# A change to a kernel

A Trainium2 kernel in raw Bass. Each change is traced through the code before it is run; then its result is given, and at the end why.

## The inputs

From the reference program:

~~~python
D_MODEL = 1024
BATCH = 1
SEQ = 256
DEPTH = 2
CHUNK = 64
HEAD_DIM = 64
QBLOCK = 128
ROPE_THETA = 10000.0
EPS = 1e-6
NEG = -1e30
A_HEADS = 8
IDX_HEADS = 4
IDX_DIM = 64
IDX_TOPK_MAX = 256
B_HEADS = 8
B_PAST_CHUNKS = 8
B_REL_CLIP = 256
C_HEADS = 8
D_HEADS = 8
D_KV_HEADS = 2
D_GROUP = D_HEADS // D_KV_HEADS
D_WINDOW = 128
D_WINDOW_CHUNKS = -(-D_WINDOW // CHUNK)
D_FF = 2816
CONV_WIDTH = 3
N_EVEN = (DEPTH + 1) // 2
N_ODD = DEPTH // 2
EVEN_SPLITS = (A_HEADS * HEAD_DIM, A_HEADS * HEAD_DIM, A_HEADS * HEAD_DIM,
               IDX_HEADS * IDX_DIM, IDX_DIM, IDX_HEADS,
               B_HEADS * HEAD_DIM, B_HEADS * HEAD_DIM, B_HEADS * HEAD_DIM)
ODD_SPLITS = (C_HEADS * HEAD_DIM, C_HEADS * HEAD_DIM, C_HEADS * HEAD_DIM, C_HEADS,
              D_HEADS * HEAD_DIM, D_KV_HEADS * HEAD_DIM, D_KV_HEADS * HEAD_DIM)
EVEN_IN = sum(EVEN_SPLITS)
ODD_IN = sum(ODD_SPLITS)
EVEN_OUT = (A_HEADS + B_HEADS) * HEAD_DIM
DEPTH_2 = 1
CONV_CH = D_MODEL
CONV_K = 31
def setup_inputs(seed=0):
    out = dict(first_inputs(seed))
    for name, value in second_inputs(seed + 1).items():
        if name != "x":
            out[name + "_2"] = value
    return out
def setup_inputs(seed=0):
    import zlib
    import numpy as np
    out = dict(_drawn_inputs(seed))
    spreads = {}
    factors = {'sinks': 8.0,
     'conv_dw_b_2': 8.0,
     'conv_ln_g_2': 3.172,
     'conv_ln_b_2': 26.839,
     'delta_norm_g_2': 3.784,
     'g_pl_2': 23.722,
     'g_pl_proj_2': 9.739,
     'g_ffn_2': 2.715}
    for name, (base, spread) in spreads.items():
        noise = np.random.default_rng([zlib.crc32(name.encode()), seed]).standard_normal(out[name].shape)
        drawn = base * np.exp(spread * noise) if base else spread * noise
        out[name] = jnp.asarray(drawn.astype(out[name].dtype))
    for name, factor in factors.items():
        out[name] = (out[name] * factor).astype(out[name].dtype)
    return out
~~~

## The kernel

This version passes the check below. Parts that the changes do not touch are left out, as marked.

~~~python
from contextlib import ExitStack
import numpy as np
import concourse.bass as bass
from concourse import mybir
ALU = mybir.AluOpType
ACT = mybir.ActivationFunctionType
AX = mybir.AxisListType
F32 = mybir.dt.float32
F32R = mybir.dt.float32r
P = 128
TOK = 256
TT = TOK // P
D = 1024
KT = D // P
HD = 64
FF = 2816
FT = FF // P
# ... lines 18 to 40 left out
    for layer in range(2):
# ... lines 42 to 77 left out
HEADS = 8
LEVELS = [2, 4, 8, 16, 32, 64]
TICKS = 8
# ... lines 81 to 118 left out
        self.at, self.parts, self.n = {}, [], 0
    def add(self, name, a):
        a = np.ascontiguousarray(a, np.float32).reshape(P, -1)
        self.at[name] = (self.n, a.shape[1])
# ... lines 123 to 126 left out
def constants_1():
# ... lines 128 to 130 left out
    causal, window = [], []
# ... lines 132 to 152 left out
    both = lambda forward, backward: np.stack([forward, backward], 1).astype(np.float32)
# ... lines 154 to 164 left out
    for layer in range(2):
# ... lines 166 to 193 left out
    def one(self, key=0):
        self.values[key] = len(self.values) + 1
        return self.sem, 1
    def at(self, key=0):
        return self.sem, self.counted[key] if self.counted else 1
EVENTS = {
# ... lines 200 to 214 left out
    "copied": "a block that needs no rope is copied from its bank, (layer, b, t)",
    "block_turned": "a block is feature-major in its bank, (layer, b, t)",
    "turned_copied": "and copied to fm or fmi",
    "key_squares": "sum of squares of the centred keys, t",
    "key_rstd_ready": "their reciprocal deviations",
    "index_product": "queries times keys, u",
# ... lines 221 to 232 stand in the diff
    "exps": "exponentials and their sums, (layer, e)",
    "sink_started": "least logits minus the negative sinks of four heads, (layer, g)",
    "sinks_done": "the sinks' exponentials, (layer, g)",
    "probs_turned": "exponentials with the keys in the rows, in their bank, (layer, e)",
    "probs_copied": "and copied to probT",
    "values_done": "exponentials times values, (layer, e)",
    "mixed_made": "the same of four heads over the sums, token-major, (layer, g)",
# ... lines 240 to 301 left out
    "second_values": "the same times beta, (h, r)",
    "o_product": "outputs of both directions in bank 6, h",
    "o_squared": "sum of squares of the outputs, (h, t)",
    "o_rstd_ready": "their reciprocal deviations, h",
    "o_final": "outputs normalized and gated in xn, (h, t)",
    "glu_cleared": "zeros around glu's channels",
# ... lines 308 to 320 stand in the diff
    "conv_silu": "silu, doubled, q",
    "conv_high": "the same rounded into xhi",
    "conv_low": "the same's remainders in xlo",
    "conv_out_read": "product with the gate, of conv_out or delta_out, key of the slot",
    "mix_made": "sum of the two, q",
    "mix_high": "the same rounded into xhi",
# ... lines 327 to 352 left out
def heads(a, b):
# ... lines 354 to 380 left out
AB_SPINS = (10, 2)
# ... lines 382 to 388 stand in the diff
MIX_SLOTS = [("ab", -1, 0)] + [(slot[0], r, 2 * i) for r, slots in enumerate(ROUNDS) for i, slot in enumerate(slots)] \
# ... lines 390 to 417 left out
def tap_schedule():
    ready = {key[1]: r * TICKS + tick + 1 for key, r, tick in MIX_SLOTS if key[0] == "glu"}
# ... lines 420 to 427 left out
def build(nc, dram, counted, stop=None):
# ... lines 429 to 435 left out
    with ctx:
        S = {name: Event(ctx.enter_context(nc.semaphore(name)), counted.get(name)) for name in EVENTS}
# ... lines 438 to 445 left out
        def sb(name, shape, dt=F32, where=ctx):
            return where.enter_context(nc.sbuf_tensor(name, shape, dt))
# ... lines 448 to 456 left out
        ident = sb("ident", [P, P])[:, :]
        rows = sb("rows", [P, dram["rows"].shape[1]])
        sumsq = sb("sumsq", [P, TT])
        rstd = sb("rstd", [P, TT])
# ... lines 461 to 466 stand in the diff
        with ExitStack() as area:
# ... lines 468 to 474 left out
        with ExitStack() as area:
# ... lines 476 to 482 left out
            bias = sb("bias", [P, 8, 384], F32, area)
# ... lines 484 to 498 left out
            gate = sb("gate", [P, 4, TT * 8], F32, area)
            lowest = sb("lowest", [P, 2, 4, TT], F32, area)
            total = sb("total", [P, 2, 4, TT], F32, area)
# ... lines 502 to 507 stand in the diff
                cacc = sb("cacc", [P, KT, TOK], F32, convs)
# ... lines 509 to 517 left out
            decay = sb("decay", [P, TT, 16], F32, area)
# ... lines 519 to 544 left out
            o_rstd = sb("o_rstd", [P, TT], F32, area)
            glu_in = sb("glu_in", [P, 3, TOK + 30], F32, area)
# ... lines 547 to 552 stand in the diff
            hhi2 = sb("hhi2", [P, FT, TOK], F32R, area)
            hlo2 = sb("hlo2", [P, FT, TOK], F32R, area)
# ... lines 555 to 565 left out
        ps = ctx.enter_context(nc.psum_tensor("ps", [P, 8, 512], F32))
        block = ctx.enter_context(nc.Block())
        def C(name):
            if name in const1_at:
                a, n = const1_at[name]
                return cst1[:, a:a + n]
            a, n = const2_at[name]
            return cst2[:, a:a + n]
        def pair_of(name, r):
            return C(name)[:, r * P:(r + 1) * P]
# ... lines 576 to 587 left out
        row_at, r = {}, 0
# ... lines 589 to 609 left out
        def qk_of(kind, h, t):
# ... lines 611 to 616 left out
            return query, fm[rows_, {"A": 1, "B": 3, "C": 2}[kind], h // 2, 0:w]
        def v_of(kind, h, s):
            if kind == "D":
                return v1[:, s, (h // 4) * HD:(h // 4 + 1) * HD]
# ... lines 621 to 626 stand in the diff
            return [k for k, _ in dict(LAYERS)[layer]].index(key)
        def proj_bank(b, t):
# ... lines 629 to 655 left out
        def _(sp):
            sp.dma_start(ident, dram["ident"]).then_inc(ident_loaded, 16)
            for t in range(TT):
                sp.dma_start(x[:, t, 0:D], dram["x"][t * P:(t + 1) * P, :]).then_inc(x_loaded[t], 16)
                if t == 0:
                    sp.dma_start(gain[:, :], dram["gains"][0:1, :].broadcast_to([P, D])).then_inc(gain_0_loaded, 16)
# ... lines 662 to 670 left out
        def _(pool):
# ... lines 672 to 684 left out
            def deviation(k, t):
# ... lines 686 to 688 left out
                pool.tensor_tensor(rstd[:, t:t + 1], sumsq[:, t:t + 1], half_power[:, 0:1], ALU.pow).then_inc(*S["rstd_ready"].one((k, t)))
                if k == 4:
                    pool.wait_ge(*S["rstd_ready"].at((k, t)))
            def deviation_5(t):
# ... lines 693 to 696 left out
                rstd_of(rstd_5[:, c], sumsq_5[:, c], 1.0 / D, EPS).then_inc(*S["rstd_ready"].one((5, t)))
# ... lines 698 to 703 left out
            pool.dma_start(cst1[:, :], dram["consts1"]).then_inc(consts_loaded, 16)
            pool.dma_start(rows[:, :], dram["rows"].broadcast_to([P, rows.shape[1]])).then_inc(rows_loaded, 16)
            pool.wait_ge(*S["key_squares"].at(TT - 1))
            rstd_of(key_rstd[:, :], key_var[:, :], 1.0 / HD, EPS).then_inc(*S["key_rstd_ready"].one())
            pool.dma_start(bias[:, :, :], dram["rel"].rearrange("p (h c) -> p h c", h=8)).then_inc(bias_loaded, 16)
            pool.dma_start(par1[:, :], dram["params1"]).then_inc(params_loaded, 16)
            pool.wait_ge(bias_loaded, 16)
            pool.memset(bias[0:64, :, 64:128], MASKED / 8).then_inc(*S["bias_ready"].one(0))
            pool.memset(bias[0:64, :, P + 192:P + 256], MASKED / 8).then_inc(*S["bias_ready"].one(1))
            for k in range(1, 5):
# ... lines 714 to 725 stand in the diff
                if h >= HEADS:
                    return
                if i == 4:
                    pool.wait_ge(*S["qk_squared"].at((h, 3)))
                    for m in range(2):
                        by = 4.0 * (P if m == 0 else 1)
# ... lines 732 to 745 left out
            def split_half(n, half):
                if n in POOL_SLOTS:
                    pool.wait_ge(*S["weights_high"].at((n, half)))
                    c = slice(half * SLOT // 2, (half + 1) * SLOT // 2)
                    pool.tensor_tensor(wlo[:, n % RING, c], raw[:, n % RAW, c], whi[:, n % RING, c].bitcast(F32),
                                       ALU.subtract).then_inc(*S["pool_weights_low"].one((n, half)))
# ... lines 752 to 773 left out
            pool.dma_start(pl_gain[:, :], dram["gains"][NORMS:NORMS + 1, :].broadcast_to([P, D])).then_inc(p_loaded, 16)
# ... lines 775 to 781 left out
        def _(pe):
# ... lines 783 to 852 left out
            def index_scores(units):
                pe.wait_ge(*S["turned_copied"].at(("even", 0, 0)))
                pe.wait_ge(*S["turned_copied"].at(("even", 0, 1)))
                for u in units:
# ... lines 857 to 859 left out
                    r = slice(base(h), base(h) + HD)
# ... lines 861 to 877 stand in the diff
                    kind, h = head_of(layer, e)
# ... lines 879 to 891 left out
                if e is not None:
                    if e == 0:
                        for h in (6, 7):
                            pe.wait_ge(*(S["index_relu"] if layer == "even" else S["forget_bias"]).at(h))
# ... lines 896 to 912 left out
                bank = logit_bank(layer, s)
# ... lines 914 to 1019 left out
            def decay_sums():
                pe.wait_ge(consts2_loaded, 16)
                pe.wait_ge(*S["decay_ready"].at())
                for t in range(TT):
                    for r in range(2):
                        g = decay[:, t, r * 8:r * 8 + 8]
                        c = t * 16 + r * 8
# ... lines 1027 to 1032 stand in the diff
                if i == 3:
                    c = ORDINAL_OF_CONV[("qk", h)]
# ... lines 1035 to 1042 left out
                if i == 5:
# ... lines 1044 to 1051 left out
                    if h % 2 == 0:
                        c = ORDINAL_OF_CONV[("v", h // 2)]
                        pe.wait_ge(*S["conv_gated"].at(("v", h // 2)))
                        for m in range(2):
                            for t in range(TT):
                                last = nc.tensor.transpose(ps[:, 2, (2 * m + t) * P:(2 * m + t + 1) * P],
                                                           conv[:, c % 2, m, t * P:(t + 1) * P], ident)
                        last.then_inc(*S["v_turned"].one(h // 2))
# ... lines 1060 to 1071 stand in the diff
                                                qk_feat[:, 1, :], start=True, stop=True)
                    last.then_inc(*S["key_products"].one(h))
# ... lines 1074 to 1089 left out
            def level_step(h, i):
# ... lines 1091 to 1100 left out
                by = prod[:, i % 2, :, :] if i else inv
# ... lines 1102 to 1188 left out
            def conv_norm(i):
                if i == 0:
                    pe.wait_ge(*S["taps31"].at((KT - 1, 31)))
                    for j in range(KT):
                        last = nc.tensor.matmul(ps[:, 2, 0:TOK], C("mean").broadcast_to([P, P]), cacc[:, j, :], start=(j == 0), stop=(j == KT - 1))
                    last.then_inc(*S["conv_mean"].one())
                if i == 1:
                    for q in range(4):
                        pe.wait_ge(*S["conv_squared"].at(q))
                        for j in range(2):
                            last = nc.tensor.matmul(ps[:, 2, TOK:2 * TOK], C("mean").broadcast_to([P, P]),
# ... lines 1200 to 1202 left out
                if i == 2:
                    pe.wait_ge(*S["conv_rstd"].at())
# ... lines 1205 to 1211 stand in the diff
                    for i in range(4):
                        last = nc.tensor.transpose(ps[:, 4 + 2 * t + half, i * P:(i + 1) * P],
                                                   xn[:, t, (4 * half + i) * P:(4 * half + i + 1) * P], ident)
# ... lines 1215 to 1268 left out
            pe.wait_ge(ident_loaded, 16)
            for t in range(TT):
                turn_norm(0, t)
            for li, (layer, blocks) in enumerate(LAYERS):
                for at, place in enumerate(POSITIONS[layer]):
                    if place:
                        what, a, i = place
                        if what == "proj":
# ... lines 1277 to 1279 left out
                            if (layer, a, i) == ("odd", 0, 0):
# ... lines 1281 to 1283 left out
                    if place in TURNS[layer]:
# ... lines 1285 to 1290 stand in the diff
                up(li, 2 * li + 1)
# ... lines 1292 to 1347 left out
        def _(act):
            split_to = [0]
            def split(last):
                while split_to[0] <= min(last, len(plan) - 1):
# ... lines 1352 to 1355 left out
                    act.activation(used(whi, n), used(raw, n), ACT.Copy).then_inc(*S["weights_high"].one((n, 1)))
# ... lines 1357 to 1390 left out
            def norm_behind_out(k, last):
# ... lines 1392 to 1394 left out
                if k == 3:
                    act.dma_start(gain_5, dram["gains"][5:6, :].broadcast_to([P, D])).then_inc(gain_5_loaded, 16)
# ... lines 1397 to 1418 left out
            def round_turned(k, parts=((0, 0), (0, 1), (1, 0), (1, 1))):
                for t, half in parts:
                    act.wait_ge(*S["norm_turned"].at((k, t, half)))
                    act.activation(operand(k)[0][:, 4 * half:4 * half + 4, t * P:(t + 1) * P],
                                   ps[:, 4 + 2 * t + half, :].rearrange("p (i c) -> p i c", i=4), ACT.Copy,
                                   scale=par_at("delta_norm_g_2", 0) if k == "o" else 1.0)\
                        .then_inc(*S["norm_high"].one((k, t, half)))
            def copy_block(layer, blocks, b, t):
# ... lines 1427 to 1434 left out
                act.activation(dst, ps[:, proj_bank(b, t), :], ACT.Copy).then_inc(*S["copied"].one((layer, b, t)))
# ... lines 1436 to 1443 left out
            def index_relus(units):
                for u in units:
# ... lines 1446 to 1448 left out
                        act.wait_ge(*S["index_sum"].at(u - 2))
# ... lines 1450 to 1459 stand in the diff
                    act.wait_ge(*S["probs_turned"].at((layer, e)))
                    if e >= 2:
                        act.wait_ge(*S["values_done"].at((layer, e - 2)))
                    act.activation(probT[:, e % 2, :], ps[:, 6, 0:3 * P], ACT.Copy).then_inc(*S["probs_copied"].one((layer, e)))
                what, e = step_at(layer, s)
                if what == "head":
# ... lines 1466 to 1476 left out
                if what == "mixed":
                    kt = 2 * OUT_SLOT[e]
                    act.wait_ge(*S["mixed_turned"].at((layer, e)))
                    act.activation(mhi[:, kt:kt + 2, :], ps[:, logit_bank(layer, s), :].rearrange("p (m c) -> p m c", m=2),
                                   ACT.Copy).then_inc(*S["mixed_high"].one((layer, e)))
            def copy_early(li):
                for j in range(EARLY):
# ... lines 1484 to 1486 left out
                    act.activation(xn[:, 0, j * 512:(j + 1) * 512], ps[:, j, :], ACT.Copy).then_inc(*S["early_copied"].one((li, j)))
            def up(li):
                copy_early(li)
                act.wait_ge(params_loaded, 16)
                for j in range(FT + 2):
                    if j < FT:
# ... lines 1493 to 1497 left out
                        for m in range(2):
                            c = m * FT + j
                            act.activation(cv[:, j % 2, m, :], ps[:, up_bank(j), m * TOK:(m + 1) * TOK], ACT.Identity,
                                           bias=par_at(f"conv_b{li}", c), scale=par_at(f"conv_w{li}", 2 * 2 * FT + c))\
# ... lines 1502 to 1506 left out
                    if j >= 2:
                        i = j - 2
                        act.wait_ge(*S["hidden"].at((li, i)))
                        act.activation(hhi[:, i, :], hf[:, i % 2, :], ACT.Copy).then_inc(*S["hidden_high"].one((li, i)))
            def up2():
                copy_early(2)
                for j in range(FT + 1):
# ... lines 1514 to 1524 left out
                    if j >= 1:
                        i = j - 1
                        act.wait_ge(*S["hidden"].at((2, i)))
                        act.activation(hhi2[:, i, :], hf2[:, i % 2, :], ACT.Copy).then_inc(*S["hidden_high"].one((2, i)))
            def evacuate(key):
# ... lines 1530 to 1532 left out
                if key[0] in ("qk", "v"):
                    c = ORDINAL_OF_CONV[key]
                    for m in range(2):
# ... lines 1536 to 1538 left out
                        act.activation(conv[:, c % 2, m, :], src[:, m * TOK:(m + 1) * TOK], ACT.Copy,
                                       scale=par_at("taps5", 2 * 3 * HEADS + channel_tile(key, m)))\
                            .then_inc(*S["conv_begun"].one((key, m)))
                elif key[0] in ("glu", "z"):
# ... lines 1543 to 1547 left out
                    else:
                        act.activation(tanh[:, TANH_OF[key], :], src, ACT.Tanh, scale=0.5).then_inc(*S["tanh_made"].one(key))
# ... lines 1550 to 1552 left out
            def conv_tanh(key):
# ... lines 1554 to 1558 left out
                act.activation(tanh[:, TANH_OF[name], :].rearrange("p (m c) -> p m c", m=2), conv[:, c % 2, :, :], ACT.Tanh,
                               scale=0.5).then_inc(*S["tanh_made"].one(name))
            def prepare(h, i):
# ... lines 1562 to 1572 left out
                if i == 4:
                    act.wait_ge(*S["qk_rstd_ready"].at(h))
                    for y in range(4):
                        act.activation(qk_tok[:, h % 2, y // 2, y % 2, :], ps[:, 2, y * P:(y + 1) * P], ACT.Copy,
                                       scale=qk_rstd[:, y:y + 1]).then_inc(*S["qk_scaled"].one((h, y)))
# ... lines 1578 to 1590 left out
                if i == 6:
# ... lines 1592 to 1594 left out
                    for r in range(2):
                        act.activation(cross_ratio[:, r, :], ps[:, 2, (1 + r) * P:(2 + r) * P], ACT.Exp,
                                       bias=rest_sum[:, r, r * 8 + h:r * 8 + h + 1]).then_inc(*S["cross_ratio_made"].one((h, r)))
                    for y in range(4):
# ... lines 1599 to 1604 stand in the diff
                    act.activation(turned, ps[:, 5, :].rearrange("p (y c) -> p y c", y=4), ACT.Copy)\
                        .then_inc(*S["inverse_t"].one((h, 1)))
# ... lines 1607 to 1620 left out
            def level(h, i):
                if not 0 <= h < HEADS:
                    return
                if i == 0:
                    act.wait_ge(*S["triangle_made"].at(h))
                    act.activation(turned, upper[:, h % 2, :, :], ACT.Copy).then_inc(*S["upper_rounded"].one(h))
# ... lines 1627 to 1637 left out
            def chain(h, i):
                if not 0 <= h < HEADS:
                    return
                if i == 0:
# ... lines 1642 to 1644 left out
                    for r in range(2):
                        act.activation(values[:, first_tile(r), :], ps[:, 6, r * P:(r + 1) * P], ACT.Copy,
                                       scale=beta[:, r, r * 8 + h:r * 8 + h + 1]).then_inc(*S["first_values"].one((h, r)))
                if i == 1:
                    act.wait_ge(*S["second_solved"].at(h))
                    for r in range(2):
                        t = 1 - r
                        act.activation(values[:, second_tile(r), :], ps[:, 6, t * P:(t + 1) * P], ACT.Copy,
                                       scale=beta[:, t, r * 8 + h:r * 8 + h + 1]).then_inc(*S["second_values"].one((h, r)))
# ... lines 1654 to 1663 left out
            def conv_norm(i):
# ... lines 1665 to 1673 left out
                if 3 <= i < 7:
# ... lines 1675 to 1678 left out
                    for m in range(2):
                        j = 2 * q + m
                        act.activation(cacc[:, j, :], cacc[:, j, :], ACT.Identity, scale=half_g[:, j:j + 1],
                                       bias=par_at("conv_ln_b_2", j)).then_inc(*S["conv_affine"].one(j))
                    act.wait_ge(*S["conv_affine"].at(2 * q + 1))
                    act.activation(tanh[:, q % 2, :].rearrange("p (m c) -> p m c", m=2), cacc[:, 2 * q:2 * q + 2, :],
                                   ACT.Tanh, scale=0.5).then_inc(*S["conv_tanh"].one(q))
            def round_conv(q):
# ... lines 1687 to 1689 left out
                act.activation(xhi[:, 2 * q:2 * q + 2, :], cacc[:, 2 * q:2 * q + 2, :], ACT.Copy).then_inc(*S["conv_high"].one(q))
            def decay_logs():
                act.wait_ge(*S["ab_abs"].at())
                act.activation(ab[:, 2, :, 0:16], ab[:, 1, :, 0:16], ACT.Exp, scale=-1.0).then_inc(*S["act_step"].one(0))
                act.activation(neg_rate[:, :], row_at["a_log_2"], ACT.Exp).then_inc(*S["act_step"].one(1))
                act.wait_ge(*S["act_step"].at(0))
                act.activation(ab[:, 3, :, 0:16], ab[:, 2, :, 0:16], ACT.Ln, bias=1.0).then_inc(*S["ab_ln"].one())
                act.activation(ab[:, 3, :, 16:32], ab[:, 0, :, 16:32], ACT.Tanh, scale=0.5).then_inc(*S["beta_tanh"].one())
            first_norm()
            for li, (layer, blocks) in enumerate(LAYERS):
                for at, place in enumerate(POSITIONS[layer]):
# ... lines 1701 to 1713 left out
                    if place in TURNS[layer]:
                        copy_turned(layer, blocks, *TURNS[layer][place])
                    if layer == "even" and place in INDEX_AT:
# ... lines 1717 to 1722 stand in the diff
                norm_behind_down(2 * li + 2, slot_of[(f"down{li}", FT // 2 - 1)])
            for r in range(len(ROUNDS)):
# ... lines 1725 to 1730 stand in the diff
                    if r < HEADS and i == 3:
                        conv_tanh(("qk", r))
# ... lines 1733 to 1748 left out
            for q in range(4):
# ... lines 1750 to 1752 left out
                act.activation(zhi[:, 2 * q:2 * q + 2, :], gts[:, 0, 2 * q:2 * q + 2, :], ACT.Copy).then_inc(*S["mix_high"].one(q))
# ... lines 1754 to 1764 left out
            for b in range(2):
                split(slot_of[(("gate", b), 1)] + AHEAD)
                for t in range(TT):
                    act.wait_ge(*summed(slot_of[(("gate", b), 1)], t))
# ... lines 1769 to 1775 left out
        def _(dve):
# ... lines 1777 to 1789 left out
            def split_half(n, half):
                if n not in POOL_SLOTS:
                    dve.wait_ge(*S["weights_high"].at((n, half)))
                    c = slice(half * SLOT // 2, (half + 1) * SLOT // 2)
                    dve.tensor_tensor(wlo[:, n % RING, c], raw[:, n % RAW, c], whi[:, n % RING, c].bitcast(F32),
                                      ALU.subtract).then_inc(*S["weights_low"].one((n, half)))
                split_to[0] = n + 1
            def normalize(k, tiles=range(TT)):
# ... lines 1798 to 1803 left out
                for t in tiles:
                    dve.wait_ge(*S["rstd_ready"].at((k, t)))
                    for half in range(2):
                        c = slice(half * 512, (half + 1) * 512)
                        by = gain_5 if k == 5 else gain
# ... lines 1809 to 1866 left out
            def scale_x(t):
                dve.wait_ge(*S["rstd_ready"].at((4, t)))
# ... lines 1869 to 1926 left out
            def index_keys(t):
# ... lines 1928 to 1930 left out
                link(dve.scalar_tensor_tensor(ks[:, 0, t, :], ks[:, 1, t, :], key_rstd[:, t:t + 1],
                                              row_at["idx_k_ln_g"], ALU.mult, ALU.mult))
                link(dve.tensor_tensor(ks[:, 1, t, :], ks[:, 0, t, :], row_at["idx_k_ln_b"], ALU.add))
                rope(heads_of(ks[:, 1, t, :], 1), 1, t, [heads_of(dst[:, 256:320], 1), heads_of(dst[:, 320:384], 1)],
# ... lines 1935 to 1951 stand in the diff
            def index_sums(units):
# ... lines 1953 to 1973 left out
            def pick():
# ... lines 1975 to 1977 left out
            def divide(layer, g):
# ... lines 1979 to 1987 left out
                by = inverse[at].rearrange("p h t -> p t h").unsqueeze(3).broadcast_to([P, TT, 4, HD])
# ... lines 1989 to 1991 left out
            def attend(layer, s):
# ... lines 1993 to 1996 left out
                bank = logit_bank(layer, s)
                if what == "head":
# ... lines 1999 to 2008 left out
                    if kind == "D" and e % 4 == 3:
                        dve.wait_ge(*S["logits"].at((layer, e, TT - 1)))
                        sinks = nsink[:, 4 * (g % 2):4 * (g % 2) + 4].unsqueeze(2).broadcast_to([P, 4, TT])
                        dve.tensor_tensor(sunk[:, g % 2, :, :], lowest[:, g % 2, :, :], sinks, ALU.subtract)\
                            .then_inc(*S["sink_started"].one((layer, g)))
                if what == "mixed":
                    kt = 2 * OUT_SLOT[e]
                    dve.wait_ge(*S["mixed_high"].at((layer, e)))
                    dve.tensor_tensor(mlo[:, kt:kt + 2, :], ps[:, bank, :].rearrange("p (m c) -> p m c", m=2),
                                      mhi[:, kt:kt + 2, :].bitcast(F32), ALU.subtract).then_inc(*S["mixed_low"].one((layer, e)))
# ... lines 2019 to 2045 left out
            def up2():
                for j in range(FT + 1):
                    if j == 9:
                        dve.wait_ge(*S["p_high"].at())
                        dve.tensor_tensor(plo[:, :, :], ps[:, 4, :].rearrange("p (k c) -> p k c", k=2),
                                          phi[:, :, :].bitcast(F32), ALU.subtract).then_inc(*S["p_low"].one())
# ... lines 2052 to 2084 left out
            def decay_totals():
                dve.wait_ge(*S["decay_summed"].at())
                dve.tensor_copy(rest_sum[:, :, :], ps[:, 7, 32:64].rearrange("p (t c) -> p t c", t=2))
# ... lines 2088 to 2093 stand in the diff
                o = ORDINAL[key]
                src = ps[:, o % 2, :]
                if key[0] in ("qk", "v"):
                    c = ORDINAL_OF_CONV[key]
                    for k in ((0, 1), (3, 4))[part]:
                        d = k - 2
                        for m in range(2):
# ... lines 2101 to 2104 left out
                            to, of = (slice(-d, TOK), slice(0, TOK + d)) if d < 0 else (slice(0, TOK - d), slice(d, TOK))
# ... lines 2106 to 2146 left out
            def long_taps(tick, part):
                taps = TAPS.get(tick, [])
                for j, k in taps[part * len(taps) // 2:(part + 1) * len(taps) // 2]:
                    src = glu_in[:, j % 3, k:k + TOK]
                    sums = ps[:, 7, (k % 2) * TOK:(k % 2 + 1) * TOK]
# ... lines 2152 to 2158 left out
                    elif k == 1:
                        if j:
                            dve.wait_ge(*S["taps31"].at((j - 1, 31)))
                        dve.tensor_scalar(sums, src, w, None, ALU.mult).then_inc(*S["taps31"].one((j, k)))
# ... lines 2163 to 2202 left out
            def level_first(h, i):
# ... lines 2204 to 2207 left out
                if i == 7:
                    dve.wait_ge(*S["check_product"].at(h))
                    dve.scalar_tensor_tensor(prod[:, 1, :, :], ps[:, 4, :].rearrange("p (y c) -> p y c", y=4), -1.0,
                                             ident.unsqueeze(1).broadcast_to([P, 4, P]), ALU.mult, ALU.add).then_inc(*S["residual"].one(h))
# ... lines 2212 to 2240 left out
            def conv_norm(i):
                if i == 0:
                    dve.wait_ge(*S["conv_mean"].at())
                    mean = ps[:, 2, 0:TOK].unsqueeze(1).broadcast_to([P, KT, TOK])
                    dve.tensor_tensor(cacc[:, :, :], cacc[:, :, :], mean, ALU.subtract).then_inc(*S["conv_centered"].one())
# ... lines 2246 to 2255 left out
                    dve.scalar_tensor_tensor(at, tanh[:, q % 2, :].rearrange("p (m c) -> p m c", m=2), 1.0, at,
                                             ALU.add, ALU.mult).then_inc(*S["conv_silu"].one(q))
# ... lines 2258 to 2264 stand in the diff
                if i >= 6:
                    for q in range(2):
# ... lines 2267 to 2272 left out
            def low_conv(q):
                dve.wait_ge(*S["conv_high"].at(q))
                at = (slice(None), slice(2 * q, 2 * q + 2), slice(None))
                dve.tensor_tensor(xlo[at], cacc[at], xhi[at].bitcast(F32), ALU.subtract).then_inc(*S["conv_low"].one(q))
            first_norm()
            for li, (layer, blocks) in enumerate(LAYERS):
                for at, place in enumerate(POSITIONS[layer]):
# ... lines 2280 to 2285 stand in the diff
                            if i == 3 and blocks[a][0] in ROTATED:
                                rope_block(layer, blocks, a, 0)
# ... lines 2288 to 2293 left out
                    if layer == "even":
# ... lines 2295 to 2302 left out
                        if place in TOP_AT:
                            take_top(TOP_AT[place])
                        if place == ("proj", 6, 1):
                            pick()
                    else:
                        if place == ("proj", 1, 0):
# ... lines 2309 to 2315 stand in the diff
                norm_behind_out(2 * li + 1, slot_of[(f"{layer}_out", OUT_SLOT[3])])
# ... lines 2317 to 2320 left out
            for r in range(len(ROUNDS)):
                for i in range(TICKS):
                    if r == 0 and i == 2:
# ... lines 2324 to 2329 stand in the diff
                        prepare(r, i)
# ... lines 2331 to 2391 left out
def kernel(**inputs):
# ... lines 2393 to 2395 left out
    def make(counted):
        nc = bacc.Bacc("TRN2", target_bir_lowering=False, num_devices=1)
        dram = {name: nc.dram_tensor(f"in_{name}", a.shape, F32, kind="ExternalInput").ap() for name, a in data.items()}
        dram["out"] = nc.dram_tensor("out", [TOK, D], F32, kind="ExternalOutput").ap()
# ... lines 2400 to 2404 left out
~~~

## The check

Each version is built for the chip and then run in the instruction-level simulator with its race detector on. The run must end, and the outputs must be finite and agree with the reference within bounds. A version can fail by a data race, a semaphore race, a deadlock, NaN or inf, wrong values, a read of memory that it has not written, or a refusal by the build. The simulator fills memory that was never written with NaN and refuses most reads of bytes that still belong to an earlier tile.

## Change 1, to the kernel above

~~~diff
--- before.py
+++ after.py
@@ -221,12 +221,13 @@
     "index_relu": "relu of the product, u",
     "index_sum": "and added to the score",
     "bias_ready": "half of the bias by distance is loaded and masked",
-    "gate_abs": "absolute value of the forget gate's input",
-    "gate_exp": "exp of minus that",
-    "gate_ln": "ln(1 + that)",
-    "gate_ready": "minus eight times the gate's logarithm",
-    "nsink_ready": "minus the sinks",
-    "forget_sum": "running sum of head h in its bank",
+    "gate_made": "the forget gate's input, absolute; minus eight times the gate's logarithm; minus the sinks",
+    "gate_log": "exp of minus the absolute value; ln(1 + that)",
+    "rows_cleared": "zeros around the running sums' rows, by layer",
+    "rows_summed": "running sums of all heads in rows 0 to 7 of bank 6, by layer",
+    "rows_high": "the same rounded",
+    "rows_low": "columns with ones in rows h and 32 + h; the sums' remainders in rows 32 to 39, by layer",
+    "forget_sum": "running sum of head h in every row of its bank",
     "forget_bias": "bias of head h",
     "products": "queries times keys of head e of the layer, (layer, e)",
     "logits": "minus the logits of a tile, and the least of them, (layer, e, t)",
@@ -308,13 +309,12 @@
     "tanh_used": "the doubled product with the sigmoid is written",
     "slot_read_act": "tanh of both gates is written",
     "taps31": "a tap of channel tile j, (j, k); k = 31: the sum of both sums",
-    "conv_mean": "mean in bank 2",
+    "conv_mean": "mean in bank 2; the reciprocal deviation in every row of it",
     "conv_centered": "mean subtracted",
     "conv_squared": "squares, q",
     "conv_square_used": "and their mean, q",
     "conv_var": "variance and epsilon",
     "conv_rstd": "reciprocal deviation",
-    "conv_rstd_spread": "and in every row of bank 2",
     "conv_scaled": "times that, q",
     "conv_affine": "times gain plus bias, channel tile",
     "conv_tanh": "tanh of half, q",
@@ -382,7 +382,9 @@
 KVF_SPINS = (5, 2)
 TURN_ORDER = {layer: list(turns.values()) for layer, turns in TURNS.items()}
 INDEX_AT = {("proj", 2, 1): (0, 1), ("proj", 2, 2): (2, 3), ("proj", 2, 3): (4, 5), ("proj", 3, 0): (6, 7)}
-FORGET_AT = {("proj", 1, 3): range(0, 4), ("proj", 2, 0): range(4, 8)}
+FORGET_ROWS_AT = ("proj", 1, 3)
+FORGET_SPLIT_AT = ("proj", 2, 0)
+FORGET_AT = {("proj", 2, 1): range(0, 4), ("proj", 2, 3): range(4, 8)}
 TOP_AT = {("proj", 3, 1): 1, ("proj", 3, 2): 2, ("proj", 4, 0): 1, ("proj", 4, 1): 1, ("proj", 4, 2): 1,
           ("proj", 5, 1): 1, ("proj", 5, 2): 1}
 NORMS = len(GAINS) - 1
@@ -461,6 +463,7 @@
         sumsq_5 = sb("sumsq_5", [P, TT])
         rstd_5 = sb("rstd_5", [P, TT])
         half_power = sb("half_power", [P, 4])
+        pick_row = sb("pick_row", [P, 64], F32R)
         first = ExitStack()
         cst1 = sb("cst1", [P, dram["consts1"].shape[1]], F32, first)
         par1 = sb("par1", [P, dram["params1"].shape[1]], F32, first)
@@ -502,6 +505,7 @@
             sunk = sb("sunk", [P, 2, 4, TT], F32, area)
             inverse = sb("inverse", [P, 2, 4, TT], F32, area)
             nsink = sb("nsink", [P, 8], F32, area)
+            forget_row = sb("forget_row", [P, TOK], F32R, area)
         first.close()
         with ExitStack() as area:
             with ExitStack() as convs:
@@ -547,6 +551,7 @@
             gts = sb("gts", [P, 2, KT, TOK], F32, area)
             cst2 = sb("cst2", [P, dram["consts2"].shape[1]], F32, area)
             par2 = sb("par2", [P, dram["params2"].shape[1]], F32, area)
+            sum_row = sb("sum_row", [P, 4 * P], F32R, area)
             gain_5 = gts[:, 1, 0:4, :].rearrange("p k c -> p (k c)")
         with ExitStack() as area:
             sb("space1", [P, 24], F32, area)
@@ -621,6 +626,10 @@
             return (v1 if kind == "B" else v0)[:, s, h * HD:(h + 1) * HD]
         def weights_low(n):
             return S["pool_weights_low"].at((n, 1)) if n in POOL_SLOTS else S["weights_low"].at((n, 1))
+        def row_of(h):
+            return pick_row[:, h:h + 1].broadcast_to([P, P])
+        def forget_bank(h):
+            return ps[:, 6 + h // 2 % 2, h % 2 * TOK:(h % 2 + 1) * TOK]
         def tile_logits(t):
             return slice(0, P) if t == 0 else slice(P, 3 * P)
         def block_at(layer, key):
@@ -714,12 +723,16 @@
                 load_gain(k)
                 if k < 4:
                     norm(k)
+                if k == 2:
+                    pool.wait_ge(*S["rstd_ready"].at((2, TT - 1)))
+                    pool.memset(forget_row[:, :].bitcast(F32), 0.0).then_inc(*S["rows_cleared"].one("odd"))
                 if k == 3:
                     pool.dma_start(cst2[:, :], dram["consts2"]).then_inc(consts2_loaded, 16)
                     pool.dma_start(par2[:, :], dram["params2"]).then_inc(params2_loaded, 16)
             for t in range(TT):
                 deviation(4, t)
                 deviation_5(t)
+            pool.memset(sum_row[:, :].bitcast(F32), 0.0).then_inc(*S["rows_cleared"].one("mixer"))
             pool.memset(glu_in[:, :, :], 0.0).then_inc(*S["glu_cleared"].one())
             pool.wait_ge(consts2_loaded, 16)
             def prepare(h, i):
@@ -861,17 +874,22 @@
                     nc.tensor.matmul(ps[:, 6 + u % 2, 0:P * (t + 1)], fmi[r, h // 2, t * P:(t + 1) * P],
                                      fmi[r, 2, 0:P * (t + 1)], start=True, stop=True)\
                         .then_inc(*S["index_product"].one(u))
+            def forget_rows():
+                pe.wait_ge(consts_loaded, 16)
+                pe.wait_ge(*S["gate_made"].at("ready"))
+                for s in range(TT):
+                    last = nc.tensor.matmul(ps[0:8, 6, 0:TOK], gate[:, 3, s * 8:(s + 1) * 8],
+                                            C("upto")[:, s * TOK:(s + 1) * TOK], start=(s == 0), stop=(s == 1))
+                last.then_inc(*S["rows_summed"].one("odd"))
             def forget_sums(of_heads):
-                pe.wait_ge(consts_loaded, 16)
-                pe.wait_ge(*S["gate_ready"].at())
+                if of_heads[0] == 0:
+                    pe.wait_ge(*S["rows_low"].at("pick"))
+                    pe.wait_ge(*S["rows_low"].at("odd"))
+                else:
+                    pe.wait_ge(*S["forget_bias"].at(of_heads[0] - 1))
                 for h in of_heads:
-                    if h >= 2:
-                        pe.wait_ge(*S["forget_bias"].at(h - 2))
-                    for s in range(TT):
-                        last = nc.tensor.matmul(ps[:, 6 + h % 2, 0:TOK],
-                                                gate[:, 3, s * 8 + h:s * 8 + h + 1].broadcast_to([P, P]),
-                                                C("upto")[:, s * TOK:(s + 1) * TOK], start=(s == 0), stop=(s == 1))
-                    last.then_inc(*S["forget_sum"].one(h))
+                    nc.tensor.matmul(forget_bank(h), row_of(h), forget_row[:, :], start=True, stop=True)\
+                        .then_inc(*S["forget_sum"].one(h))
             def attend(layer, s):
                 e = head_at(layer, s - 3)
                 if e is not None:
@@ -1027,6 +1045,11 @@
                         nc.tensor.matmul(ps[:, 7, c:c + 8], pair_of("cum", r), g, start=True, stop=True)
                         last = nc.tensor.matmul(ps[:, 7, 32 + c:40 + c], pair_of("tail", r), g, start=True, stop=True)
                 last.then_inc(*S["decay_summed"].one())
+                for r in range(2):
+                    for t in range(TT):
+                        last = nc.tensor.matmul(ps[0:8, 6, (2 * r + t) * P:(2 * r + t + 1) * P],
+                                                decay[:, t, r * 8:r * 8 + 8], pair_of("cum", r), start=True, stop=True)
+                last.then_inc(*S["rows_summed"].one("mixer"))
             def prepare(h, i):
                 if h >= HEADS:
                     return
@@ -1060,12 +1083,10 @@
                 if i == 6:
                     if h % 2 == 0:
                         pe.wait_ge(*S["v_made"].at(h // 2))
-                    for r in range(2):
-                        for t in range(TT):
-                            col = decay[:, t, r * 8 + h:r * 8 + h + 1]
-                            last = nc.tensor.matmul(ps[:, 2, (2 * r + t) * P:(2 * r + t + 1) * P], col.broadcast_to([P, P]),
-                                                    pair_of("cum", r), start=True, stop=True)
-                    last.then_inc(*S["sums_spread"].one(h))
+                    if h == 0:
+                        pe.wait_ge(*S["rows_low"].at("mixer"))
+                    nc.tensor.matmul(ps[:, 2, :], row_of(h), sum_row[:, :], start=True, stop=True)\
+                        .then_inc(*S["sums_spread"].one(h))
                     pe.wait_ge(*S["qk_feat_made"].at(h))
                     for t in range(TT):
                         last = nc.tensor.matmul(ps[:, 3, t * TOK:(t + 1) * TOK], qk_feat[:, 1, t * P:(t + 1) * P],
@@ -1205,7 +1226,7 @@
                     for t in range(TT):
                         last = nc.tensor.matmul(ps[:, 2, t * P:(t + 1) * P], conv_rsd[:, t:t + 1].broadcast_to([P, P]), ident,
                                                 start=True, stop=True)
-                    last.then_inc(*S["conv_rstd_spread"].one())
+                    last.then_inc(*S["conv_mean"].one("rstd"))
             def turn_o(t):
                 pe.wait_ge(*S["o_final"].at((HEADS - 1, t)))
                 for half in range(2):
@@ -1285,6 +1306,8 @@
                         turn_block(layer, blocks, *TURNS[layer][place])
                     if layer == "even" and place in INDEX_AT:
                         index_scores(INDEX_AT[place])
+                    if layer == "odd" and place == FORGET_ROWS_AT:
+                        forget_rows()
                     if layer == "odd" and place in FORGET_AT:
                         forget_sums(FORGET_AT[place])
                     attend(layer, at - FIRST_STEP[layer])
@@ -1450,10 +1473,14 @@
                     act.activation(rel[:, u % 2, 0:P * (t + 1)], ps[:, 6 + u % 2, 0:P * (t + 1)], ACT.Relu)\
                         .then_inc(*S["index_relu"].one(u))
             def gate_logs():
-                act.wait_ge(*S["gate_abs"].at())
-                act.activation(gate[:, 2, :], gate[:, 1, :], ACT.Exp, scale=-1.0).then_inc(*S["gate_exp"].one())
-                act.wait_ge(*S["gate_exp"].at())
-                act.activation(gate[:, 3, :], gate[:, 2, :], ACT.Ln, bias=1.0).then_inc(*S["gate_ln"].one())
+                act.wait_ge(*S["gate_made"].at("abs"))
+                act.activation(gate[:, 2, :], gate[:, 1, :], ACT.Exp, scale=-1.0).then_inc(*S["gate_log"].one("exp"))
+                act.wait_ge(*S["gate_log"].at("exp"))
+                act.activation(gate[:, 3, :], gate[:, 2, :], ACT.Ln, bias=1.0).then_inc(*S["gate_log"].one("ln"))
+            def forget_high():
+                act.wait_ge(*S["rows_summed"].at("odd"))
+                act.wait_ge(*S["rows_cleared"].at("odd"))
+                act.activation(forget_row[0:8, :], ps[0:8, 6, 0:TOK], ACT.Copy).then_inc(*S["rows_high"].one("odd"))
             def attend(layer, s):
                 e = head_at(layer, s - 2)
                 if e is not None:
@@ -1599,6 +1626,10 @@
                         r, t = y // 2, y % 2
                         act.activation(ratio[:, y, :], ratio[:, y, :], ACT.Exp,
                                        bias=neg_sum[:, t, r * 8 + h:r * 8 + h + 1]).then_inc(*S["ratio_made"].one((h, y)))
+            def sum_rows_high():
+                act.wait_ge(*S["rows_summed"].at("mixer"))
+                act.wait_ge(*S["rows_cleared"].at("mixer"))
+                act.activation(sum_row[0:8, :], ps[0:8, 6, :], ACT.Copy).then_inc(*S["rows_high"].one("mixer"))
             def level_copies(h, i):
                 if i == 0:
                     act.wait_ge(*S["joined"].at((h, i, 5)))
@@ -1717,6 +1748,8 @@
                         index_relus(INDEX_AT[place])
                     if layer == "odd" and place == ("proj", 1, 1):
                         gate_logs()
+                    if layer == "odd" and place == FORGET_SPLIT_AT:
+                        forget_high()
                     attend(layer, at - FIRST_STEP[layer])
                 norm_behind_out(2 * li + 1, slot_of[(f"{layer}_out", OUT_SLOT[3])])
                 up(li)
@@ -1725,6 +1758,8 @@
                 for i in range(TICKS):
                     if r == 0 and i == 1:
                         decay_logs()
+                    if r == 0 and i == 5:
+                        sum_rows_high()
                     level(r - 1, i)
                     if finished_slot(r, i):
                         evacuate(finished_slot(r, i))
@@ -1935,17 +1970,21 @@
                      None, ("even", b, t))
             def gate_inputs():
                 link(dve.tensor_scalar(gate[:, 1, :], gate[:, 0, :], -1.0, None, ALU.mult))
-                dve.tensor_tensor(gate[:, 1, :], gate[:, 0, :], gate[:, 1, :], ALU.max).then_inc(*S["gate_abs"].one())
+                dve.tensor_tensor(gate[:, 1, :], gate[:, 0, :], gate[:, 1, :], ALU.max).then_inc(*S["gate_made"].one("abs"))
             def gate_finish():
-                dve.wait_ge(*S["gate_ln"].at())
+                dve.wait_ge(*S["gate_log"].at("ln"))
                 link(dve.scalar_tensor_tensor(gate[:, 2, :], gate[:, 0, :], 0.0, gate[:, 3, :], ALU.min, ALU.subtract))
-                dve.tensor_scalar(gate[:, 3, :], gate[:, 2, :], -8.0, None, ALU.mult).then_inc(*S["gate_ready"].one())
-                dve.tensor_scalar(nsink[:, :], row_at["sinks"], -1.0, None, ALU.mult).then_inc(*S["nsink_ready"].one())
+                dve.tensor_scalar(gate[:, 3, :], gate[:, 2, :], -8.0, None, ALU.mult).then_inc(*S["gate_made"].one("ready"))
+                dve.tensor_scalar(nsink[:, :], row_at["sinks"], -1.0, None, ALU.mult).then_inc(*S["gate_made"].one("sinks"))
+            def forget_low():
+                dve.wait_ge(*S["rows_high"].at("odd"))
+                dve.tensor_tensor(forget_row[32:40, :], ps[0:8, 6, 0:TOK], forget_row[0:8, :].bitcast(F32), ALU.subtract)\
+                    .then_inc(*S["rows_low"].one("odd"))
             def forget_biases(of_heads):
                 for h in of_heads:
-                    dve.wait_ge(*S["forget_sum"].at(h))
-                    dve.tensor_tensor(bias[:, h, 0:P], ps[:, 6 + h % 2, 0:P], C("causal")[:, 0:P], ALU.add)
-                    dve.tensor_tensor(bias[:, h, P:3 * P], ps[:, 6 + h % 2, 0:TOK], C("causal")[:, P:3 * P], ALU.add)\
+                    dve.wait_ge(*S["forget_sum"].at(h | 1))
+                    dve.tensor_tensor(bias[:, h, 0:P], forget_bank(h)[:, 0:P], C("causal")[:, 0:P], ALU.add)
+                    dve.tensor_tensor(bias[:, h, P:3 * P], forget_bank(h), C("causal")[:, P:3 * P], ALU.add)\
                         .then_inc(*S["forget_bias"].one(h))
                 if of_heads[-1] == 7:
                     dve.wait_ge(*S["forget_bias"].at(7))
@@ -2088,6 +2127,10 @@
                 dve.tensor_scalar(neg_sum[:, :, :], ps[:, 7, 0:32].rearrange("p (t c) -> p t c", t=2), -1.0, None, ALU.mult)\
                     .then_inc(*S["neg_sum_made"].one())
                 dve.wait_ge(*S["neg_sum_made"].at())
+            def sum_rows_low():
+                dve.wait_ge(*S["rows_high"].at("mixer"))
+                dve.tensor_tensor(sum_row[32:40, :], ps[0:8, 6, :], sum_row[0:8, :].bitcast(F32), ALU.subtract)\
+                    .then_inc(*S["rows_low"].one("mixer"))
             def evacuate(key, part):
                 if part and key[0] not in ("qk", "v"):
                     return
@@ -2258,7 +2301,7 @@
                 if 3 <= i < 7:
                     q = i - 3
                     if q == 0:
-                        dve.wait_ge(*S["conv_rstd_spread"].at())
+                        dve.wait_ge(*S["conv_mean"].at("rstd"))
                     at = cacc[:, 2 * q:2 * q + 2, :]
                     dve.tensor_tensor(at, at, ps[:, 2, 0:TOK].unsqueeze(1).broadcast_to([P, 2, TOK]), ALU.mult)\
                         .then_inc(*S["conv_scaled"].one(q))
@@ -2280,6 +2323,9 @@
                     if layer == "even" and place == ("proj", 0, 3):
                         dve.wait_ge(consts_loaded, 16)
                         dve.wait_ge(rows_loaded, 16)
+                        dve.wait_ge(ident_loaded, 16)
+                        dve.tensor_tensor(pick_row[:, 0:8], ident[:, 0:8], ident[:, 32:40], ALU.add)\
+                            .then_inc(*S["rows_low"].one("pick"))
                     if place:
                         what, a, i = place
                         if what == "proj":
@@ -2309,7 +2355,9 @@
                             gate_inputs()
                         if place == ("proj", 1, 2):
                             gate_finish()
-                            dve.wait_ge(*S["nsink_ready"].at())
+                            dve.wait_ge(*S["gate_made"].at("sinks"))
+                        if place == FORGET_SPLIT_AT:
+                            forget_low()
                         if place in FORGET_AT:
                             forget_biases(FORGET_AT[place])
                     attend(layer, at - FIRST_STEP[layer])
@@ -2324,6 +2372,7 @@
                         decays()
                     if r == 0 and i == 5:
                         decay_totals()
+                        sum_rows_low()
                     chain(r - 2, i)
                     level_first(r - 1, i)
                     if i == 7:
~~~

### Trace

1. The diff in order.
- EVENTS: gate events merge into `gate_made` and `gate_log`; new `rows_cleared`, `rows_summed`, `rows_high`, `rows_low`; `conv_rstd_spread` folds into `conv_mean`.
- Schedule: row sums at (1,3), split at (2,0), head sums at (2,1) and (2,3).
- Buffers: `pick_row` [P,64], `forget_row` [P,256], `sum_row` [P,512], all F32R: 256 B, 1 KiB, 2 KiB.
- Helpers: `row_of`, `forget_bank`.
- Pool: two memsets.
- PE: `forget_rows`, new `forget_sums`, extra sums in bank 6, one spread matmul per head in bank 2, and a renamed increment.
- ACT: renamed waits, `forget_high`, `sum_rows_high`.
- DVE: `forget_low`, pairwise `forget_biases`, `sum_rows_low`, `pick_row`, renamed waits.

2. Can merged semaphores be met by wrong increments? `one` gives each key the next number. `gate_made` is DVE only: abs 1, ready 2, sinks 3. `gate_log` is ACT: exp 1, ln 2. `rows_cleared` is Pool: odd 1, mixer 2. `rows_summed` is PE: 1, 2. `rows_high` is ACT: 1, 2. `rows_low` is DVE: pick 1, odd 2, mixer 3. `conv_mean` is PE: default key 1, "rstd" 2. Each has a single incrementing engine in the order of use. The Trainium skill states strict FIFO queues for ACT and DVE, and matmuls that complete in program order. For Pool, "mixer" is separated from "odd" by later norms whose deviations depend on the odd layer. The `at` lookups use the same string keys. No printed reader of an old name remains.

3. Does `pick_row` select the right rows? `ident[:, 0:8] + ident[:, 32:40]` gives column h ones at rows h and 32+h. DVE first waits `ident_loaded`. Columns 8 to 63 stay unwritten; `row_of(h)` reads column h only, h = 0..7, broadcast across 128 output columns. No unwritten byte is read. Both inputs start at partition 0, so the different-quadrant hang does not arise.

4. Forget rows: `gate[:, 3, s * 8:(s + 1) * 8]` is a [128,8] stationary, the moving operand is 256 columns, and the output is `ps[0:8, 6, 0:TOK]`. For h=0, s=0 it uses column 0, and for h=7, s=1 column 15, exactly the old `s * 8 + h`. s=0 starts the group and s=1 accumulates in the same bank and quadrant, with no other group between. The values equal one row of the old spread result.

5. High and low parts. ACT writes `forget_row[0:8, :]` rounded after both `rows_summed` "odd" and `rows_cleared` "odd". DVE waits `rows_high` and writes `forget_row[32:40, :]` as PSUM minus high. The zero-fill cannot come later than the low write, since ACT waited for it before signalling. The inputs are partitions 0:8 of PSUM and of SBUF; the output starts at 32, a quadrant start, for 8 partitions. There is one PSUM tensor and one SBUF tensor, so neither the two-PSUM-input limit nor the two-SBUF-input hang applies. Rows 8..31 and 40..127 are zero. The matmul gives high + low in all 128 rows, close to fp32. The first DVE write of `pick_row` and the low writes both round into F32R; zero needs no rounding.

6. Is `forget_row` overwritten or written while its bytes have another owner? It sits in the second overlay. Its memset follows the wait for `rstd_ready` (2, 1), which needs layer 0's finished residual, so the down matmuls have already read the hidden values. The next feed-forward writes follow the odd attention's logits, which need `forget_bias`, which needs the `forget_sum` reads. Ordered both ways.

7. Bank 6 in the odd layer. Old code wrote banks 6 and 7 from (1,3) after `gate_ready`; new code writes bank 6 from (1,3) after `gate_made` "ready", the same dependency. Heads 0,1 use bank 6, heads 2,3 bank 7, heads 4,5 bank 6, heads 6,7 bank 7. The first group waits `rows_low` "odd" (2), so ACT's and DVE's row reads are over. DVE waits `forget_sum` of `h | 1`: for h=0 it waits for head 1, so PE has left bank 6 before DVE reads it; PE then writes bank 7. For h=4 it waits for head 5, and for h=7 head 7. The second group waits `forget_bias` of 3, after which all reads of both banks are done. Head 1's `start=True` clears written-bits only, leaving head 0's columns intact. No collision follows.

8. Does the later schedule collide with another bank user? Banks 6 and 7 are now busy up to (2,3), where old use started no later than (2,0). `proj_bank(b, t)` takes no layer, and the even layer holds banks 6 and 7 with index products up to (3,0), which suggests that projections avoid them. Attention puts turned probabilities in bank 6, but PE at e == 0 waits `forget_bias` 6 and 7. Head 7's bias follows all others on DVE, so this guard covers the new bank assignment.

9. Can that guard deadlock, or can DVE attend before bias h exists? Both need attention steps before (2,3). The gate is made from block 0 by (1,2), and a forget head needs a further query block and key block. `FIRST_STEP` and the block order are left out. The printed code calls `forget_sums` and `forget_biases` before `attend` at each place, and nothing printed shows an earlier attend. The chain itself is PE (1,3), ACT (2,0), DVE (2,0), PE (2,1), DVE (2,1), PE (2,3), DVE (2,3): acyclic. This remains a modest risk.

10. Mixer rows: r=0,t=0 fills columns 0:128 of bank 6; r=0,t=1 fills 128:256; r=1,t=1 fills 384:512. Stationary columns `r*8:r*8+8` put head h in row h. The old spread used the same `(2 * r + t)` blocks and `pair_of("cum", r)`. Each start clears bits only, and no block accumulates. `decay_ready` depends on the ab projection, hence on the completed norm reads of banks 4 to 7. DVE's `decay_totals` reads bank 7 while PE writes bank 6: different banks.

11. Mixer split. ACT reads bank 6 at round 0, tick 5, after `rows_summed` 2 and `rows_cleared` 2; DVE follows `rows_high` 2. PE waits `rows_low` 3 at h=0, i=6. Chain values in bank 6 belong to rounds from 2, after this wait. DVE's new wait at tick 5 is for ACT at the start of its tick 5, before `level(r - 1, i)` and evacuation, and ACT needs only PE's sums and Pool's memset. DVE's `decay_totals` already needed PE's adjacent sums. No cycle is visible.

12. `sum_row` lies at the end of the third overlay; its zero-fill comes after deviation 4 of both tiles, so layer 1's feed-forward has been read. PE reads it last for head 7. Fourth-overlay writes such as `hhi2` depend on the mixer's output. Which fourth-overlay tensor, if any, is filled early is left out. The spread matmul is 512 columns in one 2 KiB bank; heads 1 to 7 need no new wait since `sum_row` is constant. DVE keeps waiting `sums_spread`.

13. Conv: PE increments `conv_mean` "rstd" after the spread; DVE waits 2 there and 1 for the mean. This is the old order under another name.

14. Legality: the zero-fills go through F32 views of SBUF on Pool, which may write SBUF; Pool touches no PSUM. The Trainium skill does not say whether an F32R stationary may have step 0; the F32 form is used elsewhere. Total growth is small, and the total size is not formable.

15. No fault is established. The riskiest new access is PE overwriting bank 6 where the rows lay; `pe.wait_ge(*S["rows_low"].at("odd"))` closes it. Residual doubts are the hidden attention start and builder rules for F32R. The forecast is a pass.

Verdict before the run: it passes the check (chance of passing: 77 in 100).

### Result

The version passed the check. It also gave the right result on a Trainium2 chip.

## Why change 1 passed

A near version failed with a data race:

~~~text
PsumBankConflict: PSUM bank conflict (core 0): DVE READ(ps) and the earlier PE WRITE(ps) both use PSUM bank 6, partitions 0-31, and nothing orders them: the earlier instruction is PE instruction #2167 and engine DVE is only synchronized with PE instructions through #2166.
Prior Instruction I-3252 :  PE Matmult out=[dt.float32@ps_set+3328:[[4096, 128], [1, 256]]] in=[dt.float32r@forget_row_set:[[256, 128], [1, 256]], dt.float32r@pick_row_set+1:[[64, 128], [0, 128]]] start_tensor_calc=True stop_tensor_calc=True tile_size=(128, 128) tile_position=(0, 0)  update:S[forget_sum]++1
[cut]
~~~

From that version to this one:

~~~diff
--- before.py
+++ after.py
@@ -1983,5 +1983,5 @@
             def forget_biases(of_heads):
                 for h in of_heads:
-                    dve.wait_ge(*S["forget_sum"].at(h))
+                    dve.wait_ge(*S["forget_sum"].at(h | 1))
                     dve.tensor_tensor(bias[:, h, 0:P], forget_bank(h)[:, 0:P], C("causal")[:, 0:P], ALU.add)
                     dve.tensor_tensor(bias[:, h, P:3 * P], forget_bank(h), C("causal")[:, P:3 * P], ALU.add)\
~~~

The easiest place to break is the new pairing of heads in one PSUM bank. `forget_bank(h)` puts heads 0 and 1 in bank 6, 2 and 3 in bank 7, 4 and 5 in bank 6, 6 and 7 in bank 7. Within a group of four, PE issues its matmuls with no wait between heads. DVE may therefore read head 0 only when head 1's write is complete too. `dve.wait_ge(*S["forget_sum"].at(h | 1))` ensures this: for h = 0 it waits for 2 increments, for h = 2 for 4.

The near version waited `at(h)`. In its message, the PE write goes to `ps_set+3328`, which is 6 × 512 + 256, the second half of bank 6. Its weights are `pick_row_set+1`, so this is head 1. DVE was synchronized only one PE instruction short of it: the read of head 0 (likely the first `tensor_tensor` into `bias`). The columns differ, but the PSUM page and the message count by bank and partitions, so disjoint halves do not help.

In the other direction, while DVE reads bank 6 PE may write bank 7. PE returns to bank 6 only after `pe.wait_ge(*S["forget_bias"].at(of_heads[0] - 1))`, that is, head 3's bias. The kernel before the change gave neighbouring heads different banks (`6 + h % 2`) and waited for `forget_bias` of h - 2, so `at(h)` was enough there.

The trace in hindsight. The forecast was right. Step 7 decided it: it placed each pair in its bank and found that for h=0 DVE "waits for head 1". Step 15 ranked the overwrite of the rows in bank 6 as riskiest; that wait is also needed, but the near version failed at the pair wait.

Step 8's "suggests that projections avoid them", step 9's attention start and gate timing, step 10's source of `decay_ready` and step 12's early fills rested on left-out lines or inference. The pass shows no deadlock, race or build refusal there, and the builder accepted the step-0 `pick_row` operand, which the message also prints as `[0, 128]`. The chip run separately gave the right result.

To carry over. When a change packs two results of one engine into the same partitions of a single PSUM bank, with no wait between their writes, check that the reader of the first waits for the last write to that bank, since disjoint columns do not separate the engines, and that the writer waits for all reads before it returns to the bank.
